# A change to a kernel

A Trainium2 kernel in raw Bass. Each change is traced through the code before it is run; then its result is given, and at the end why.

## The inputs

From the reference program:

~~~python
D_MODEL = 1024
BATCH = 1
SEQ = 1024
DEPTH = 1
DEC_BATCH = 8
DEC_SEQ = 8
PAST_LEN = 1024
PAGE_SIZE = 128
HEAD_DIM = 64
NSA_HEADS = 8
NSA_KV_HEADS = 2
NSA_GROUP = NSA_HEADS // NSA_KV_HEADS
NSA_W = NSA_HEADS * HEAD_DIM
NSA_KV_W = NSA_KV_HEADS * HEAD_DIM
CMP_LEN = 32
CMP_STRIDE = 16
CMP_HID = 128
SLC_BLOCK = 64
SLC_TOPK = 16
WINDOW = 512
RET_HEADS = 4
RET_W = RET_HEADS * HEAD_DIM
RET_CHUNK = 64
MEM_HEADS = 4
MEM_W = MEM_HEADS * HEAD_DIM
N_MEM = 256
MIX_W = NSA_W + RET_W + MEM_W
IN_SIZES = (NSA_W, 2 * NSA_KV_W, 2 * NSA_KV_W, 2 * NSA_KV_W, 3 * NSA_HEADS, NSA_W, RET_W, RET_W, RET_W, RET_W, MEM_W, MEM_W)
IN_W = 2 * NSA_W + 6 * NSA_KV_W + 3 * NSA_HEADS + 4 * RET_W + 2 * MEM_W
Q_BLOCK = 128
ROPE_BASE = 10000.0
EPS = 1e-6
NEG_INF = -1e30
SCALE = HEAD_DIM ** -0.5
kernel_name = 'hymba_nsa_retention_decoder_step'
_drawn_inputs = setup_inputs
def setup_inputs(seed: int = 0) -> dict:
    key = jax.random.key(seed)
    ks = jax.random.split(key, 24)
    f32 = jnp.float32
    nrm = lambda k, s, sc: jax.random.normal(k, s, f32) * sc
    n_pages = PAST_LEN // PAGE_SIZE
    n_used = DEC_BATCH * n_pages
    n_pool = n_used + n_used // 4
    wb = min(WINDOW, PAST_LEN)
    page_table = jax.random.permutation(ks[8], n_pool)[:n_used].reshape(DEC_BATCH, n_pages).astype(jnp.int32)
    return {
        'x_prompt': nrm(ks[0], (BATCH, SEQ, D_MODEL), 1.0),
        'mem_prompt': nrm(ks[1], (BATCH, N_MEM, D_MODEL), 1.0),
        'x_sample': nrm(ks[2], (DEC_BATCH, DEC_SEQ, D_MODEL), 1.0),
        'cache_nsa_cmp': nrm(ks[3], (DEPTH, n_pool, PAGE_SIZE, 2, NSA_KV_HEADS, HEAD_DIM), 1.0),
        'cache_nsa_slc': nrm(ks[4], (DEPTH, n_pool, PAGE_SIZE, 2, NSA_KV_HEADS, HEAD_DIM), 1.0),
        'cache_nsa_win': nrm(ks[5], (DEPTH, DEC_BATCH, wb, 2, NSA_KV_HEADS, HEAD_DIM), 1.0),
        'state_ret': nrm(ks[6], (DEPTH, DEC_BATCH, RET_HEADS, HEAD_DIM, HEAD_DIM), 1.0),
        'cache_mem': nrm(ks[7], (DEPTH, DEC_BATCH, N_MEM, 2, MEM_HEADS, HEAD_DIM), 1.0),
        'page_table': page_table,
        'ln_mix': 1.0 + nrm(ks[9], (DEPTH, D_MODEL), 0.05),
        'w_in': nrm(ks[10], (DEPTH, D_MODEL, IN_W), D_MODEL ** -0.5),
        'cmp_pe': nrm(ks[11], (DEPTH, 2, CMP_LEN, HEAD_DIM), 0.1),
        'cmp_w1': nrm(ks[12], (DEPTH, 2, CMP_LEN * HEAD_DIM, CMP_HID), (CMP_LEN * HEAD_DIM) ** -0.5),
        'cmp_b1': nrm(ks[13], (DEPTH, 2, CMP_HID), 0.02),
        'cmp_w2': nrm(ks[14], (DEPTH, 2, CMP_HID, HEAD_DIM), CMP_HID ** -0.5),
        'ret_gn': 1.0 + nrm(ks[15], (DEPTH, RET_W), 0.05),
        'ln_mem': 1.0 + nrm(ks[16], (DEPTH, D_MODEL), 0.05),
        'w_mem_kv': nrm(ks[17], (DEPTH, D_MODEL, 2 * MEM_W), D_MODEL ** -0.5),
        'w_out': nrm(ks[18], (DEPTH, MIX_W, D_MODEL), MIX_W ** -0.5),
        'ln_final': 1.0 + nrm(ks[19], (D_MODEL,), 0.05),
    }
def setup_inputs(seed=0):
    import zlib
    import numpy as np
    out = dict(_drawn_inputs(seed))
    spreads = {}
    factors = {'cache_nsa_cmp': 2.764,
     'cache_nsa_slc': 4.878,
     'cmp_pe': 5.637,
     'cmp_b1': 8.0,
     'ret_gn': 4.299,
     'cache_mem': 3.24}
    for name, (base, spread) in spreads.items():
        noise = np.random.default_rng([zlib.crc32(name.encode()), seed]).standard_normal(out[name].shape)
        drawn = base * np.exp(spread * noise) if base else spread * noise
        out[name] = jnp.asarray(drawn.astype(out[name].dtype))
    for name, factor in factors.items():
        out[name] = (out[name] * factor).astype(out[name].dtype)
    return out
~~~

## The kernel

This version passes the check below. Parts that the changes do not touch are left out, as marked.

~~~python
import numpy as np
import concourse.bass as bass
from concourse import mybir
F32 = mybir.dt.float32
F32R = mybir.dt.float32r
BF16 = mybir.dt.bfloat16
I32 = mybir.dt.int32
ALU = mybir.AluOpType
ACT = mybir.ActivationFunctionType
AX = mybir.AxisListType
D = 1024
T = 1024
NDB, DS = 8, 8
NS_TOK = NDB * DS
# ... lines 15 to 17 left out
QT = T // 128
NT = QT + 1
NM = 256
WIN = 512
# ... lines 22 to 78 left out
NEAR_W = 128 + 896 + 128
class Region:
    def __init__(self, nc, at, tag):
        self.nc, self.at, self.tag = nc, at, tag
# ... lines 83 to 98 left out
def build(nc, io):
    BASE = (nc.sbuf_base + 63) // 64 * 64
    LIMIT = nc.sbuf_usable_end
    sem = {}
    def S(name):
        if name not in sem:
            sem[name] = nc.alloc_semaphore(name)
        return sem[name]
    hD = nc.dram_tensor("h_scratch", [T + NS_TOK, INW], F32, kind="Internal").ap()
# ... lines 108 to 124 left out
    ident = fix("ident", [128, 128])
    cmpb = fix("cmpb", [128, 112], BF16)
# ... lines 127 to 139 left out
    HST = 4
# ... lines 141 to 151 left out
    psum = nc.alloc_psum_tensor("psum", [128, 8 * 512], F32)
# ... lines 153 to 199 left out
    NNB = 6
# ... lines 201 to 203 left out
    rp = Region(nc, arena, "p_")
    split_at = rp.at
    QA = [rp(f"QA{i}", [128, 12, 128], F32R) for i in range(2)]
# ... lines 207 to 215 left out
    nb = rp("nb", [128, NNB])
    rw = rp("rw", [128, 2, 8])
    zt = [rp(f"zt{i}", [128, D]) for i in range(2)]
    gt = [rp(f"gt{i}", [128, 24]) for i in range(2)]
    pt_at = rp.at
    PTs = [rp(f"PT{i}", [128, 512]) for i in range(NPT0)]
    assert rp.at >= z_at, (rp.at, z_at)
    qd1_at = rp.at
    qd1 = rp("qd1", [128, 12, 128])
    mraw = nc.alloc_sbuf_tensor_at("pk_mraw", [128, M_W], F32, offset=qd1_at)
    assert 4 * M_W <= rp.at - qd1_at
    qd0_at = rp.at
    qd = [rp("qd0", [128, 12, 128]), qd1]
    near_at = rp.at
    near = nc.alloc_sbuf_tensor_at("p_near", [128, 2 * (NEAR_W - 320)], BF16, offset=near_at)
    rp.at += 2 * NEAR_W
    cmpb0 = rp("cmpb0", [128, 64], BF16)
    ks_at = rp.at
    KS = rp("KS", [128, 2, T], F32R)
# ... lines 235 to 240 stand in the diff
    Ktok = rk("Ktok", [128, 2, QT, 128])
    Kmt = rk("Kmt", [128, 2, 256])
    PTs += [rp(f"PT{i}", [128, 512]) for i in range(NPT0, NPT)]
    OT = rp("OT", [128, 384])
    Oi = [rp(f"Oi{i}", [128, 6, HD]) for i in range(2)]
    assert rk.at <= rp.at <= LIMIT, (rk.at, rp.at, LIMIT)
    ru = Region(nc, BASE, "s_")
    sg_at = ru.at
    SG = ru("SG", [128, 2, NPG, 256])
    MK = nc.alloc_sbuf_tensor_at("s_MK", [128, 4, 2, 512], F32, offset=sg_at)
    wg_at = ru.at
    WG = ru("WG", [128, 2, 4, 256])
    ru.at = wg_at + 4 * 2 * 512 * 4
    MKs = [MK, nc.alloc_sbuf_tensor_at("s_MK2", [128, 4, 2, 512], F32, offset=wg_at)]
    kt_at = ru.at
    KTs = ru("KTs", [128, 2, PAST])
    KTm = nc.alloc_sbuf_tensor_at("s_KTm", [128, 4, 2, NM], F32, offset=kt_at)
    KTw = ru("KTw", [128, 2, WIN])
    KTn = ru("KTn", [128, 2, NS_TOK])
    QP = ru("QP", [128, NDB, 64])
    QM = ru("QM", [128, 2, NDB, 32])
    PC = ru("PC", [128, 64])
    pw_at = ru.at
    PW = ru("PW", [128, WIN + 64])
    PM = nc.alloc_sbuf_tensor_at("s_PM", [128, NM], F32, offset=pw_at)
    ps_at = ru.at
    PSl = ru("PSl", [128, PAST + 64])
    qT = nc.alloc_sbuf_tensor_at("s_qT", [128, 512], F32, offset=ps_at)
    pts_at = ru.at
    PTS = ru("PTS", [128, 15, 128])
# ... lines 271 to 273 left out
    assert rq.at <= ru.at
    PTM = ru("PTM", [128, 2, 128])
    kvn = ru("kvn", [128, 512])
    csum = ru("csum", [128, 128])
    cblk = ru("cblk", [128, 14])
    OMs = ru("OMs", [128, 2, HD])
    OSp = [ru(f"OSp{i}", [128, 3, HD]) for i in range(2)]
    pp = ru("pp", [128, 64])
    sc = ru("sc", [128, 2, 14])
    sel = ru("sel", [128, 16])
    smx, snb, ssm, rs3 = ru("smx", [128, 10]), ru("snb", [128, 8]), ru("ssm", [128, 10]), ru("rs3", [128, 3])
    zs = ru("zs", [NS_TOK, D])
    pt = ru("pt", [1, NDB * NPG], I32)
    gs = ru("gs", [NS_TOK, 24])
# ... lines 288 to 299 stand in the diff
    dxh = [rd(f"xh{i}", [128, KT, 128], F32R) for i in range(2)]
    dxl = [rd(f"xl{i}", [128, KT, 128], F32R) for i in range(2)]
    xr = [rd(f"xr{i}", [128, D]) for i in range(2)]
    assert rd.at <= split_at + 4 * 12 * 128 * 4
    rd = Region(nc, ks_at, "d_")
# ... lines 305 to 310 stand in the diff
    UNITS = [(i, l) for i, g in BLOCKS for l in (range(4 * g, 4 * g + 4) if g < 4 else (16, 17))]
    NV = len(UNITS)
    unit_block = [b for b, (i, g) in enumerate(BLOCKS) for _ in range(4 if g < 4 else 2)]
    last_of_block = {b: v for v, b in enumerate(unit_block)}
    of_tile = {i: [v for v, u in enumerate(UNITS) if u[0] == i] for i in range(QT)}
    by_first = sorted(range(QT), key=lambda i: of_tile[i][0])
    FIRST, SECOND = by_first[0:2]
    TILES = [6, 1, 0, 7, 5, 2, 3, 4]
    par = {i: k % 2 for k, i in enumerate(TILES)}
    rank = {i: k // 2 for k, i in enumerate(TILES)}
    prev = {i: TILES[k - 2] if k >= 2 else None for k, i in enumerate(TILES)}
    later = {i: TILES[k + 2] if k + 2 < QT else None for k, i in enumerate(TILES)}
    q_rank = {i: k - 1 for k, i in enumerate(by_first)}
    gate_rank = {i: k for k, i in enumerate(TILES[0:2] + sorted(TILES[2:], key=lambda i: of_tile[prev[i]][-1]))}
# ... lines 325 to 327 left out
    sm_before = [sum(per_unit(l) for _, l in UNITS[:v]) for v in range(NV)]
# ... lines 329 to 334 left out
    MEM_CHUNKS = (6, 14)
# ... lines 336 to 414 left out
    proj_jobs, b_steps = trunk()
# ... lines 416 to 452 left out
        at = (KT if CHUNKS[e[1]][0] else 0) + k
        return gcol[:, at:at + 1]
    def split_hi(act, e, halves):
        for half in halves:
            m = ring_at[e] + half
            act.wait_ge(S(f"w_in{half}"), 16 * (m // 2 + 1))
            if half == 0 and e[0] == "w" and e[1] >= 2:
                act.wait_ge(S("h_mm"), last_job[e[1] - 2] + 1)
            if half == 0 and e == ("c", 1):
                act.wait_ge(S("x_tr"), 2 * (NT + 2))
            raw, hi, _ = split_views(e, half)
            if e[0] == "w":
                for k in range(4):
                    nc.scalar.activation(hi[:, k], raw[:, k], ACT.Copy, scale=split_gain(e, 4 * half + k)).then_inc(S("w_hi"), 1)
# ... lines 467 to 505 left out
        at = tile_col(n) + (NS_TOK if n > QT and dst is xhi or n == QT and dst is xlo else -NS_TOK if n > QT else 0)
        return (xhi if n == QT else dst)[:, 4 * g:4 * g + 4, at:at + tile_rows(n)]
    def sp_trunk(sp):
# ... lines 509 to 519 left out
        for what, n in b_steps:
# ... lines 521 to 535 left out
            elif what == "load_rc":
                sp.wait_ge(S("c_regroup"), 2 * NIDX)
                sp.dma_start(retc[:], io["c_ret"]).then_inc(S("r_const"), 16)
                sp.dma_start(gnb[:], io["ret_gn"].to_broadcast([128, 256])).then_inc(S("r_const"), 16)
# ... lines 540 to 542 left out
            elif what == "load_r":
                load_r(sp, n)
                if n == 2:
                    sp.wait_ge(S("r_zero"), 2)
                    for i in range(4):
                        pr, par = i // 2, i % 2
                        q = slice(64 * par, 64 * par + 64)
                        sp.dma_start(BDs[q, :, pr, q], io["state_ret"][0, :, 2 * pr + par].rearrange("b d e -> d b e")).then_inc(S("r_state"), 16)
            elif what == "r_bd_out":
                sp.wait_ge(S("r_bd"), QT)
                for par in range(2):
                    q = slice(64 * par, 64 * par + 64)
                    sp.dma_start(io["new_ret_p"][0, 0, par::2].rearrange("h d e -> d h e"), BD[q, :, q]).then_inc(S("r_stout"), 16)
            elif what == "r_s_out":
                sp.wait_ge(S("r_ns"), 4)
                for i in range(4):
                    pr, par = i // 2, i % 2
                    q = slice(64 * par, 64 * par + 64)
                    sp.dma_start(io["new_ret_s"][0, :, 2 * pr + par].rearrange("b d e -> d b e"), BDs[q, :, pr, q]).then_inc(S("r_stout"), 16)
# ... lines 562 to 580 left out
    def load_q(sp, i):
# ... lines 582 to 587 left out
        for j in range(2):
            sp.dma_start(qd[par[i]][64 * j:64 * j + 64], qD[:, 128 * i:128 * i + 128].rearrange("(h d) t -> d h t", d=HD)).then_inc(S(f"p_q{par[i]}"), 16)
    def pool_trunk(pool):
# ... lines 591 to 594 left out
        pool.dma_start(pD[:, :, 0:1], io["page_table"].rearrange("b (p o q) -> (b p) o q", o=1, q=1).to_broadcast([NDB * NPG, NPG, 1]), allow_slow_non_contiguous=True).then_inc(S("row_in"), 16)
# ... lines 596 to 603 left out
        for what, n in b_steps:
            if what == "gather" and n < NDB // 2:
                if n >= 1:
                    pool.wait_ge(S("c_regroup"), 4 * n)
                pool.indirect_dma_start(G[:].rearrange("c p a k d -> c (p a k d)"), None,
                                        io["cache_nsa_cmp"][0].rearrange("o (c p) a k d -> (o c) (p a k d)", p=16),
                                        bass.IndirectOffsetOnAxis(ap=rowi[1][:, n:n + 1], axis=0)).then_inc(S("g_in"), 16)
# ... lines 611 to 620 left out
            elif what == "ev":
# ... lines 622 to 630 left out
                dst = new_mem[128 * (t - NT):128 * (t - NT) + 128, c:c + w] if j in MEM_CHUNKS else hD[128 * t:128 * t + r, c:c + w]
                pool.dma_start(dst, hst[n % HST][0:r, 0:w]).then_inc(S(f"h_out{n % HST}"), 16)
# ... lines 633 to 664 left out
    def rope(pool, ch, n):
# ... lines 666 to 679 left out
        pool.tensor_tensor(o[:, :, 1], rtmp[0:r, 2], rtmp[0:r, 3], ALU.add).then_inc(S("r_rope"), 1)
    def rstd(t):
        return small[0:tile_rows(t), 48 + t:49 + t]
    def pe_trunk(pe):
        def project(q, ks=range(KT)):
# ... lines 685 to 698 left out
            if k == KT - 1:
                l.then_inc(S("h_mm"), 1)
# ... lines 701 to 727 left out
        def second(idx):
# ... lines 729 to 735 left out
            nb = 2 if u < NDB // 2 else 1
# ... lines 737 to 748 left out
        nc.tensor.transpose(bank(7, 2 * KT), graw[:], ident[0:2 * KT, 0:2 * KT]).then_inc(S("gain_tr"), 1)
        for what, n in b_steps:
# ... lines 751 to 777 left out
            elif what == "pe":
                pe.wait_ge(S("c_const"), 64)
                pe.wait_ge(S("x_lo"), 2 * (NT + 2))
                nc.tensor.transpose(bank(7, 32), pe_raw[:], ident[0:32, 0:32]).then_inc(S("c_pe"), 1)
# ... lines 782 to 827 left out
    def act_trunk(act):
        act.dma_start(ident[:], io["c_ident"]).then_inc(S("ident_in"), 16)
# ... lines 830 to 838 left out
        for what, n in b_steps:
# ... lines 840 to 851 left out
            elif what == "rrow":
                act.wait_ge(S("c_kv"), kv_count(NIDX - 1))
                for g in range(2):
                    act.wait_ge(S("rrow_tr"), g + 1)
                    nc.scalar.activation(rrow[:, 512 * g:512 * g + 512], bank(4 + g), ACT.Copy, scale=SCALE).then_inc(S("rrow"), 1)
            elif what in ("split_a", "split_b"):
                split_hi(act, n, (int(what == "split_b"),))
            elif what == "table":
                act.wait_ge(S("r_done"), 2 * NT)
                nc.scalar.activation(small[:, 152:153], ident[:, 0:1], ACT.Exp).then_inc(S("p_table"), 1)
            elif what == "ev" and by_act(proj_jobs[n][0]):
                j, t = proj_jobs[n]
                src, dst = job_out(n), hst[n % HST][0:tile_rows(t)]
                if t == QT:
                    act.wait_ge(S("h_fold"), sum(by_act(k) and u == QT for k, u in proj_jobs[:n + 1]))
                    src = dst[:, 0:w_n[j]]
                else:
                    act.wait_ge(S("h_mm"), n + 1)
# ... lines 870 to 872 left out
                if j == NCH - 1:
                    nc.scalar.activation(dst[:, 0:256], src, ACT.Copy, scale=rstd(t)).then_inc(S("h_evac_act"), 1)
                elif j == 5:
                    nc.scalar.activation(dst[:, 0:256], src[:, 0:256], ACT.Copy, scale=rstd(t)).then_inc(S("h_part"), 1)
                    nc.scalar.activation(dst[:, 256:280], src[:, 256:280], ACT.Sigmoid, scale=rstd(t)).then_inc(S("h_evac_act"), 1)
                else:
                    nc.scalar.activation(dst[:, 0:256], src, ACT.Silu, scale=rstd(t)).then_inc(S("h_evac_act"), 1)
            elif what == "tr":
                if n >= 2:
                    act.wait_ge(S("c_mm"), n - 1)
                if n < 8:
# ... lines 884 to 886 left out
                    dst, src = pe_views(n, cthi)
                    nc.scalar.copy(dst, src).then_inc(S("c_peh"), 1)
                act.wait_ge(S("c_tr"), n + 1)
                dst, src = ct_views(n, cthi)
                nc.scalar.copy(dst, src).then_inc(S("c_hi"), 1)
            elif what == "gelu":
# ... lines 893 to 900 left out
                nc.scalar.activation(hid[n % 2][:, 0:m, 0:63], bank(6, 64 * m).rearrange("p (g c) -> p g c", c=64)[:, :, 0:63],
                                     ACT.Gelu_apprx_tanh, bias=small[:, 64 + v:65 + v]).then_inc(S("c_gelu"), 1)
            elif what == "sec" and n == NIDX - 2:
                act.wait_ge(S("c_l2"), n + 1)
                for kv in range(2):
                    rows = slice(64 * kv, 64 * kv + 64)
                    nc.scalar.copy(KCp[rows, kv, :], psum[rows, 512 * 7:512 * 7 + 64]).then_inc(S("c_kcp_hi"), 1)
# ... lines 908 to 918 left out
            elif what == "qtr":
                act.wait_ge(S("p_q0"), 32)
                act.wait_ge(S("w_split"), 2 * len(ring))
                nc.scalar.copy(QA[0][:, 4 * n:4 * n + 4, :], qd[0][:, 4 * n:4 * n + 4, :]).then_inc(S("q0_hi"), 1)
            elif what == "ktr":
                act.wait_ge(S("p_ktr"), n + 1)
                for kv in range(2):
                    hv, _, src = k_views(n, kv)
                    nc.scalar.copy(hv, src).then_inc(S("p_khi"), 1)
    def dve_trunk(dve):
# ... lines 929 to 934 left out
        def keep(idx):
# ... lines 936 to 944 left out
            else:
                dve.wait_ge(S("c_kcp_hi"), 2)
                nc.vector.tensor_tensor(KCp[64:128, 0, :], psum[0:64, 512 * 7:512 * 7 + 64], KCp[0:64, 0, :].bitcast(F32), ALU.subtract).then_inc(S("c_kv"), 1)
# ... lines 948 to 950 left out
        for what, n in b_steps:
            if what == "ss":
                r = tile_rows(n)
                dve.wait_ge(S("x_ss"), n + 1)
                nc.vector.tensor_scalar(small[0:r, 16 + n:17 + n], small[0:r, n:n + 1], 1.0 / D, EPS, ALU.mult, ALU.add).then_inc(S("x_ms"), 1)
# ... lines 956 to 968 left out
            elif what == "ev" and proj_jobs[n][1] == QT:
                j = proj_jobs[n][0]
                dve.wait_ge(S("h_mm"), n + 1)
                if n >= HST:
                    dve.wait_ge(S(f"h_out{n % HST}"), 16 * (n // HST))
                dst, at = hst[n % HST][0:NS_TOK, 0:w_n[j]], 512 * (n % 4)
                ch.step(nc.vector.tensor_copy(dst, psum[NS_TOK:2 * NS_TOK, at:at + w_n[j]]))
                if by_act(j):
                    nc.vector.tensor_tensor(dst, dst, job_out(n), ALU.add).then_inc(S("h_fold"), 1)
                else:
                    ch.step(nc.vector.tensor_tensor(dst, dst, job_out(n), ALU.add))
                    nc.vector.tensor_scalar(dst, dst, rstd(QT), None, ALU.mult).then_inc(S("h_evac_dve"), 1)
            elif what == "ev" and not by_act(proj_jobs[n][0]):
                j, t = proj_jobs[n]
                dve.wait_ge(S("h_mm"), n + 1)
                if n >= HST:
                    dve.wait_ge(S(f"h_out{n % HST}"), 16 * (n // HST))
                dst = hst[n % HST][0:tile_rows(t), 0:w_n[j]]
                if turned(j, t):
                    _, tok = turned_parts(j, t)
                    dve.wait_ge(S("rrow"), 2)
                    nc.vector.tensor_tensor(dst, job_out(n), rrow[:, tok:tok + 256], ALU.mult).then_inc(S("h_evac_dve"), 1)
                else:
                    nc.vector.tensor_scalar(dst, job_out(n), rstd(t), None, ALU.mult).then_inc(S("h_evac_dve"), 1)
            elif what == "tr":
                dve.wait_ge(S("c_hi"), n + 1)
                if n < 8:
                    dst, src = pe_views(n, ctlo)
                    hv, _ = pe_views(n, cthi)
                    nc.vector.tensor_tensor(dst, src, hv.bitcast(F32), ALU.subtract).then_inc(S("c_pel"), 1)
                dst, src = ct_views(n, ctlo)
                hv, _ = ct_views(n, cthi)
                nc.vector.tensor_tensor(dst, src, hv.bitcast(F32), ALU.subtract).then_inc(S("c_lo"), 1)
# ... lines 1002 to 1004 left out
            elif what == "gelu":
                u, v = item(n)
                if u == 0:
                    dve.wait_ge(S("c_mm"), 4 * n + 4)
                    nc.vector.tensor_tensor(small[:, 64 + v:65 + v], psum[:, 512 * 6 + 256:512 * 6 + 257], b1[:, v:v + 1], ALU.add).then_inc(S("c_bias"), 1)
# ... lines 1010 to 1028 left out
            elif what == "qlo":
                dve.wait_ge(S("q0_hi"), n + 1)
                dve.wait_ge(S("h_mm"), last_job[NCH - 2] + 1)
                nc.vector.tensor_tensor(QB[0][:, 4 * n:4 * n + 4, :], qd[0][:, 4 * n:4 * n + 4, :], QA[0][:, 4 * n:4 * n + 4, :].bitcast(F32), ALU.subtract).then_inc(S("q0_lo"), 1)
            elif what == "maskb":
# ... lines 1034 to 1038 left out
                nc.vector.tensor_copy(cmpb[:], mraw[:, 320:432]).then_inc(S("p_maskb"), 1)
# ... lines 1040 to 1099 left out
    class retention_dve:
# ... lines 1101 to 1120 left out
        def norm(self, n):
# ... lines 1122 to 1129 left out
            nc.vector.tensor_tensor(oc, o, mu.rearrange("p (h o) -> p h o", o=1).to_broadcast([r, 4, HD]), ALU.subtract).then_inc(S("r_o"), 1)
# ... lines 1131 to 1161 left out
        def finish(self):
            dve, ch = self.dve, self.ch
            v, sd, rs = small[:, 80:116], small[:, 116:152], small[:, 116:152]
            nc.vector.tensor_scalar(v, v, 1.0 / HD, EPS, ALU.mult, ALU.add).then_inc(S("r_ve"), 1)
# ... lines 1166 to 1168 left out
            for n in range(NT):
# ... lines 1170 to 1172 left out
                nc.vector.tensor_tensor(oc, oc, rs[0:r, 4 * n:4 * n + 4].rearrange("p (h o) -> p h o", o=1).to_broadcast([r, 4, HD]), ALU.mult).then_inc(S("r_done"), 1)
# ... lines 1174 to 1190 left out
    def softmaxes(v):
        i, l = UNITS[v]
        base, at = 1024 * ((v + 1) % 2), sm_before[v]
        if l >= 16:
            m = l - 16
            return [(at + j, 24 + 2 * m + j, 3, 2 * m + j, 0, NM, [(base + 512 * j, NM)], 256 * j) for j in range(2)]
        g, j = l // 4, l % 2
        h, k0 = g + 4 * j, 0 if l % 4 < 2 else max(0, i - WIN // 128)
        n = 128 * (i + 1 - k0)
        halves = [(base, n)] if n <= 512 else [(base, n // 2), (base + 512, n // 2)]
        if l % 4 < 2:
            return [(at, 6 * g + j, 0, h, 0, n, halves, 0)]
        if k0 == 0:
            halves = [(base + NC, n)] if n + NC <= 512 else [(base + NC, n // 2), (base + 512 + NC, n // 2)]
            c_at = base
        else:
            c_at = base + 512 + (n // 2 if i == QT - 1 else 448)
        return [(at, 6 * g + 2 + j, 1, h, k0, n, halves, 0), (at + 1, 6 * g + 4 + j, 2, h, 0, 64, [(c_at, NC)], 640)]
# ... lines 1209 to 1224 left out
        for _, _, b, h, _, _, views, _ in softmaxes(v):
# ... lines 1226 to 1248 left out
    def schedule():
        chunks, steps, waiting, outs = [], [], [], []
        act_of, turn, ranks = [], [0], {}
        def add(c):
            kind = c[0]
            copied = kind in ("p", "mk", "mt", "kt", "st")
            act_of.append(turn[0] % 2 == 0 if copied else kind == "sw")
            turn[0] += copied
            chunks.append(c)
            steps.append(("t", len(chunks) - 1))
# ... lines 1259 to 1270 left out
        def pv():
# ... lines 1272 to 1274 left out
            a, k, _ = chunks[pair[1]][2][-1]
# ... lines 1276 to 1378 left out
    def s_view(s):
        at, n = s[6][0]
        if len(s[6]) == 1:
            return psum[:, at:at + n]
        return psum[:, at:at + 1024].rearrange("p (a b) -> p a b", a=2)[:, :, 0:n]
# ... lines 1384 to 1403 left out
    def y_out(n, jj):
        t = D_ORDER[n]
        dst = io["y_prompt"][0, 128 * t:128 * t + 128, :] if t < QT else io["y_sample"].rearrange("b s d -> (b s) d")
        return dst if jj is None else dst[:, 512 * jj:512 * jj + 512]
    def sp_attend(sp):
        load_q(sp, SECOND)
        wait_stored(sp, len(proj_jobs) - 1)
# ... lines 1411 to 1437 left out
        for what, n in p_steps:
# ... lines 1439 to 1451 left out
                    sp.dma_start(on_s[DS * b:DS * b + DS], oD[64 * b:64 * b + 64, :].rearrange("(h s) (r d) -> s h r d", s=DS, d=HD)).then_inc(S("on_in"), 16)
                    sp.dma_start(om_s[DS * b:DS * b + DS], omD[32 * b:32 * b + 32, :].rearrange("(h s) d -> s h d", s=DS)).then_inc(S("on_in"), 16)
            elif what == "load_w":
                if n == 0:
                    sp.wait_ge(S("p_tr"), place["sv", NPAIR - 1] + 1)
                if n >= 2:
                    sp.wait_ge(S("dw_split"), 2 * (n - 1))
                sp.dma_start(dwraw[n % 2][:], wo_src[n // 2][:, 4 * (n % 2):4 * (n % 2) + 4, :]).then_inc(S(f"dw_in{n % 2}"), 16)
            elif what == "load_m":
                t = D_ORDER[n]
# ... lines 1462 to 1468 stand in the diff
                sp.dma_start(mt[n % 2][0:tile_rows(t)], mD[128 * t:128 * t + tile_rows(t), :]).then_inc(S(f"d_m{n % 2}"), 16)
            elif what == "load_x":
# ... lines 1471 to 1476 stand in the diff
            elif what == "y" and n == NT - 1:
                sp.wait_ge(S("d_y"), 2 * n + 2)
                sp.dma_start(y_out(n, 1), y_half(yo, n, 1)).then_inc(S("y_last"), 16)
        for i in range(2):
            sp.wait_ge(S(f"y_out{i}"), 16 * len(range(i, NT - 1, 2)))
        sp.wait_ge(S("y_last"), 32)
    def s_prob(k, w):
        if k < 8:
            return PSl[:, 128 * k:128 * k + w]
# ... lines 1486 to 1488 left out
    def pe_attend(pe, finish):
        pe.wait_ge(S("p_klo"), 10)
        wait_evac(pe, max(q for q, (j, _) in enumerate(proj_jobs) if not by_act(j)))
        last = len(proj_jobs) - 1
        assert last % 4 == 0 and all(by_act(j) for j, _ in proj_jobs[last - 3:])
        pe.wait_ge(S("vc_zero"), 1)
        pe.wait_ge(S("p_kw"), 2)
        def qk(v):
            i, l = UNITS[v]
            if v < 2:
                wait_evac(pe, last - 1 + v)
            if v == 0:
                pe.wait_ge(S("q0_lo"), 3)
            elif v == of_tile[i][0] and i != FIRST:
                pe.wait_ge(S("p_qs"), 3 * q_rank[i] + 2)
            elif l == 16 and i != FIRST:
# ... lines 1505 to 1513 stand in the diff
            for par in range(2):
                l = nc.tensor.matmul(out[64 * par:64 * par + 64], QP[:, 2 * p + par, :], keys(par), start=True, stop=True, skip_group_check=True)
            return l
        def transposes(c):
            kind = p_chunks[c]
            if c >= 3:
                wait_chunk_read(pe, c - 3)
            o = bank(4 + c % 3)
            if kind[0] == "p":
                _, v, tiles = kind
                sms = softmaxes(v)
                pe.wait_ge(S("p_exp"), sm_count(v) - len(sms) + 1 + tiles[-1][0])
                if v in (2, 3):
                    pe.wait_ge(S("p_zero"), 2)
                for j, (a, k, w) in enumerate(tiles):
                    at = sms[a][7] + 128 * k
                    l = nc.tensor.transpose(o[0:w, 128 * j:128 * j + 128], P[v % 2][:, at:at + w], ident[:])
            elif kind[0] == "o":
                n = kind[1]
                pe.wait_ge(S("p_ot"), n + 1)
                for j in range((numbers(BLOCKS[n][1]).stop - numbers(BLOCKS[n][1]).start) // 2):
                    l = nc.tensor.transpose(o[:, 128 * j:128 * j + 128], OT[:, 128 * j:128 * j + 128], ident[:])
            elif kind[0] == "x":
                _, d, part = kind
# ... lines 1538 to 1573 left out
            elif kind[0] == "kt":
                _, p, k = kind
# ... lines 1576 to 1595 left out
            elif kind[0] == "ss":
                _, p, a = kind
                wait_chunks_read(pe, [place["kt", p, a], place["kt", p, a + 2]])
                l = pair_scores(o, p, lambda par: KTs[:, par, 512 * a:512 * a + 512])
            elif kind[0] == "st":
                _, p, part = kind
# ... lines 1602 to 1624 left out
        def pv(pair):
# ... lines 1626 to 1636 left out
            for m in range(len(sides[0])):
                for j in range(2):
# ... lines 1639 to 1641 left out
                    _, num, b, h, k0, keys = softmaxes(vj)[a][0:6]
# ... lines 1643 to 1681 left out
    def pt_copy(eng, copy, c, sem):
# ... lines 1683 to 1685 left out
        if r < NPT0:
            for b in range(HST):
                if hst_at + 4 * WMAX * b < pt_at + 2048 * (r + 1) and pt_at + 2048 * r < hst_at + 4 * WMAX * (b + 1):
                    eng.wait_ge(S(f"h_out{b}"), 16 * len(range(b, len(proj_jobs), HST)))
# ... lines 1690 to 1692 left out
    def sample_copy(eng, copy, c, sem):
# ... lines 1694 to 1702 left out
        elif kind[0] == "sw":
            copy(PW[:, 0:WIN], src).then_inc(sem, 1)
# ... lines 1705 to 1708 left out
    def split_dst(c, lo):
        _, i, part = p_chunks[c]
# ... lines 1711 to 1718 left out
    kv_copies = [(io["new_cmp_p"][0, 0].rearrange("t a k d -> t (a k d)"), kv_rows(C_KVC)),
                 (io["new_slc_p"][0, 0].rearrange("t a k d -> t (a k d)"), kv_rows(C_KVS)),
                 (io["new_win_p"][0, 0].rearrange("t a k d -> t (a k d)"), kv_rows(C_KVW)[T - WIN:T]),
                 (io["new_cmp_s"][0].rearrange("b t a k d -> (b t) (a k d)"), kv_new(C_KVC)),
                 (io["new_slc_s"][0].rearrange("b t a k d -> (b t) (a k d)"), kv_new(C_KVS)),
                 (io["new_win_s"][0, :, WIN - DS:WIN].rearrange("b t a k d -> b t (a k d)"), kv_new(C_KVW).rearrange("(b t) n -> b t n", b=NDB))]
    def act_attend(act):
        act.wait_ge(S("h_mm"), len(proj_jobs))
        def sample_exp(p, j):
            act.wait_ge(S("s_nb"), 3 * p + j + 1)
            dst = (PC[:, 0:63], PW[:], PSl[:])[j]
            nc.scalar.activation(dst, dst, ACT.Exp, bias=snb[:, 4 + j:5 + j], scale=SCALE, accum_out=ssm[:, 4 + j:5 + j]).then_inc(S("s_exp"), 1)
        for what, n in p_steps:
            if what == "sm":
                v, (i, l) = n, UNITS[n]
                if v >= 2:
                    act.wait_ge(S("p_tr"), last_chunk[v - 2] + 1)
                if v == of_tile[i][0] and prev[i] is not None:
                    wait_norm(act, last_block[prev[i]])
                if v < 2 and i > 4:
                    act.wait_ge(S("p_zero"), 2)
                act.wait_ge(S("p_nb"), sm_count(v))
                for s in softmaxes(v):
                    g = s[0]
# ... lines 1743 to 1749 stand in the diff
                if kind[0] == "x":
                    act.wait_ge(S("p_tr"), n + 1)
                    if kind[1] < 2:
                        act.wait_ge(S("p_qk"), NV)
                    else:
                        act.wait_ge(S("d_mm"), 2 * (kind[1] - 1))
                    nc.scalar.copy(split_dst(n, False), split_src(n)).then_inc(S("p_shi"), 1)
                elif chunk_act(n):
                    if kind[0] == "p":
# ... lines 1759 to 1767 left out
            elif what == "copy_win":
                act.dma_start(io["new_win_s"][0, :, 0:WIN - DS].rearrange("b t a k d -> b (t a k d)").rearrange("b (c e) -> b c e", c=16),
                              io["cache_nsa_win"][0, :, DS:WIN].rearrange("b t a k d -> b (t a k d)").rearrange("b (c e) -> b c e", c=16)).then_inc(S("out_done"), 16)
            elif what == "copy_kv":
                if n == 0:
                    wait_stored(act, len(proj_jobs) - 1)
                act.dma_start(*kv_copies[n]).then_inc(S("out_done"), 16)
            elif what == "me":
                act.wait_ge(S("m_nb"), n + 1)
                nc.scalar.activation(PM[:], PM[:], ACT.Exp, bias=snb[:, n:n + 1], scale=SCALE, accum_out=ssm[:, n:n + 1]).then_inc(S("m_exp"), 1)
# ... lines 1778 to 1787 left out
            elif what == "y":
# ... lines 1789 to 1796 left out
                if n == NT - 1:
                    act.wait_ge(S("d_y"), 2 * n + 1)
                    act.wait_ge(S("y_rs"), 1)
                    nc.scalar.activation(y_half(yo, n, 0), y_half(yo, n, 0), ACT.Copy, scale=small[0:r, 48 + n:49 + n]).then_inc(S("y_fin"), 1)
                    act.wait_ge(S("y_fin"), 1)
                    act.dma_start(y_out(n, 0), y_half(yo, n, 0)).then_inc(S("y_last"), 16)
    def dve_attend(dve):
        ch = Link(dve, S("p_dve"))
        dve.wait_ge(S("h_mm"), len(proj_jobs))
        dve.wait_ge(S("p_maskb"), 1)
        def maxima(v):
            dve.wait_ge(S("p_qk"), v + 1)
            for s in softmaxes(v):
# ... lines 1810 to 1822 stand in the diff
                wait_norm(dve, n - 2)
            ch.step(nc.vector.reciprocal(w, ssum[:, par[i], us]))
            dve.wait_ge(S("p_gw"), gate_rank[i] + 1)
            nc.vector.scalar_tensor_tensor(out=w, in0=w, scalar=1e30, in1=gw[:, par[i], us], op0=ALU.min, op1=ALU.mult).then_inc(S("p_rw"), 1)
        def normalize(c):
            n = p_chunks[c][1]
            us = numbers(BLOCKS[n][1])
            n_g = us.stop - us.start
            w = rw[:, n % 2, 0:n_g]
            dve.wait_ge(S("p_tr"), c + 1)
# ... lines 1833 to 1835 left out
            nc.vector.tensor_tensor(Oi[n % 2][:, 0:n_g, :], bank(4 + c % 3, n_g * HD).rearrange("p (u d) -> p u d", d=HD),
                                    w.rearrange("p (u o) -> p u o", o=1).to_broadcast([128, n_g, HD]), ALU.mult).then_inc(S("pt_dve"), 1)
        def sample_top(j, of, count, sem):
            ch.step(nc.vector.tensor_reduce(out=smx[:, j:j + 1], in_=of, op=ALU.max, axis=AX.X))
            nc.vector.tensor_scalar(snb[:, j:j + 1], smx[:, j:j + 1], -SCALE, None, ALU.mult).then_inc(S(sem), 1)
            dve.wait_ge(S(sem), count)
        def sample_chunk(c):
# ... lines 1843 to 1851 left out
            elif kind[0] == "mv":
# ... lines 1853 to 1859 left out
                nc.vector.scalar_tensor_tensor(out=t, in0=oh[:, 3], scalar=colc[:, 9:10], in1=t, op0=ALU.mult, op1=ALU.add).then_inc(S("pt_dve"), 1)
                wait_chunk_read(dve, c)
                nc.vector.tensor_scalar(t, t, ssm[:, 2 + g:3 + g], None, ALU.mult).then_inc(S("m_o"), 1)
            elif kind[0] == "sc":
# ... lines 1864 to 1867 left out
                nc.vector.tensor_tensor(PW[:, WIN:WIN + 64], o[:, 128:192], m, ALU.add).then_inc(S("pt_dve"), 1)
# ... lines 1869 to 1877 left out
            elif kind[0] == "ss":
                a = kind[2]
                nc.vector.tensor_tensor(PSl[:, 512 * a:512 * a + 512].rearrange("p (n c) -> p n c", c=64), o.rearrange("p (n c) -> p n c", c=64),
                                        sel[:, 8 * a:8 * a + 8].rearrange("p (n o) -> p n o", o=1).to_broadcast([128, 8, 64]), ALU.add).then_inc(S("pt_dve"), 1)
            else:
# ... lines 1883 to 1891 left out
                nc.vector.scalar_tensor_tensor(out=t[:], in0=oh[:, :, 1], scalar=colc[:, 5:6], in1=t[:], op0=ALU.mult, op1=ALU.add).then_inc(S("pt_dve"), 1)
                wait_chunk_read(dve, c)
                nc.vector.tensor_tensor(t[:], t[:], rs3[:].rearrange("p (r o) -> p r o", o=1).to_broadcast([128, 3, HD]), ALU.mult).then_inc(S("s_o"), 1)
        for what, n in p_steps:
# ... lines 1896 to 1938 left out
                nc.vector.tensor_tensor(dwlo[m // 2][:, ks], dwraw[m % 2][:, 2 * (n % 2):2 * (n % 2) + 2], dwhi[m // 2][:, ks].bitcast(F32), ALU.subtract).then_inc(S("dw_split"), 1)
            elif what == "y":
                r = tile_rows(D_ORDER[n])
                if n == 0:
                    dve.wait_ge(S("d_const"), 16)
                v, v0 = small[0:r, 16 + n:17 + n], small[0:r, 96 + n:97 + n]
                for jj in range(2):
# ... lines 1946 to 1952 left out
                    nc.vector.tensor_tensor(y_half(yt, n, jj), psum[0:r, o:o + 512], x, ALU.add).then_inc(S("d_sum"), 1)
                dve.wait_ge(S("d_ss"), 2 * n + 1)
                ch.step(nc.vector.tensor_scalar(v0, small[0:r, n:n + 1], 1.0 / D, EPS, ALU.mult, ALU.add))
                if n == NT - 1:
                    nc.vector.tensor_tensor(y_half(yo, n, 0), y_half(yt, n, 0), gf[0:r, 0:512], ALU.mult).then_inc(S("d_y"), 1)
                dve.wait_ge(S("d_ss"), 2 * n + 2)
                nc.vector.scalar_tensor_tensor(out=v, in0=small[0:r, 80 + n:81 + n], scalar=1.0 / D, in1=v0, op0=ALU.mult, op1=ALU.add).then_inc(S("d_ms"), 1)
# ... lines 1960 to 1975 left out
    def pool_mix_group(pool, ch, n):
# ... lines 1977 to 1979 left out
        if g == 0:
            pool.wait_ge(S(f"p_z{par[i]}"), 48 * (rank[i] + 1))
# ... lines 1982 to 1990 left out
    def pool_gates(pool, i):
        pool.wait_ge(S(f"p_g{par[i]}"), 16 * (rank[i] + 1))
# ... lines 1993 to 1999 left out
    def pool_attend(pool):
        ch = Link(pool, S("p_pool"))
        pool.wait_ge(S("h_mm"), len(proj_jobs))
        for i in range(2):
            pool.memset(P[i][:, 704:768], 0.0).then_inc(S("p_zero"), 1)
        wait_stored(pool, len(proj_jobs) - 1)
        def load_z(i):
            rows = slice(128 * i, 128 * i + 128)
            if prev[i] is not None:
                pool.wait_ge(S(f"p_mxo{par[i]}"), 16 * rank[i])
            pool.dma_start(gt[par[i]][:], hD[rows, C_G:C_G + 24]).then_inc(S(f"p_g{par[i]}"), 16)
            for o, c, n in ((0, C_ZN, 512), (512, C_ZR, 256), (768, C_ZM, 256)):
                pool.dma_start(zt[par[i]][:, o:o + n], hD[rows, c:c + n]).then_inc(S(f"p_z{par[i]}"), 16)
# ... lines 2013 to 2028 left out
        for what, n in p_steps:
            if what == "q":
                i, part = n
                split = 3 * q_rank[i] + part + 1
                pool.wait_ge(S(f"p_q{par[i]}"), 32 * (rank[i] + 1))
# ... lines 2034 to 2037 left out
                pool.tensor_copy(QA[par[i]][:, to, :], raw).then_inc(S("p_qh"), 1)
                pool.wait_ge(S("p_qh"), 3 * q_rank[i] + part + 1)
                pool.tensor_tensor(QB[par[i]][:, to, :], raw, QA[par[i]][:, to, :].bitcast(F32), ALU.subtract).then_inc(S("p_qs"), 1)
# ... lines 2041 to 2056 left out
            elif what == "norm":
# ... lines 2058 to 2060 left out
                if n == last_block[i]:
                    pool.wait_ge(S("p_mix"), n + 1)
                    pool.dma_start(mD[128 * i:128 * i + 128, :], zt[par[i]][:]).then_inc(S(f"p_mxo{par[i]}"), 16)
# ... lines 2064 to 2078 left out
    with nc.Block() as block:
        @block.sync
        def _(sp):
# ... lines 2082 to 2086 left out
        def _(pe):
            pe_attend(pe, pe_trunk(pe))
        @block.scalar
        def _(act):
# ... lines 2091 to 2093 left out
        def _(dve):
# ... lines 2095 to 2097 left out
        def _(pool):
# ... lines 2099 to 2106 left out
def kernel(**inputs):
# ... lines 2108 to 2110 left out
    arrays, io = {}, {}
    for name, a in {**inputs, **constants()}.items():
        a = np.ascontiguousarray(a)
        arrays[f"in_{name}"] = a
        io[name] = nc.dram_tensor(f"in_{name}", a.shape, mybir.dt.from_np(a.dtype), kind="ExternalInput").ap()
    for name, shape in _OUTS:
        io[name] = nc.dram_tensor(f"out_{name}", shape, F32, kind="ExternalOutput").ap()
# ... lines 2118 to 2120 left out
~~~

## The check

Each version is built for the chip and then run in the instruction-level simulator with its race detector on. The run must end, and the outputs must be finite and agree with the reference within bounds. A version can fail by a data race, a semaphore race, a deadlock, NaN or inf, wrong values, a read of memory that it has not written, or a refusal by the build. The simulator fills memory that was never written with NaN and refuses most reads of bytes that still belong to an earlier tile.

## Change 1, to the kernel above

~~~diff
--- before.py
+++ after.py
@@ -235,6 +235,7 @@
     KW = rp("KW", [128, 2, NC + T + NC], F32R)
     v_at = rp.at
     V = rp("V", [128, 2, QT, 128])
+    km_at = rp.at
     KM = rp("KM", [128, 4, NM], F32R)
     VM = rp("VM", [128, 2, 256])
     rk = Region(nc, rp.at, "pk_")
@@ -288,12 +289,13 @@
     cnew = ru("cnew", [128, 4 * 64 + 8])
     on_s = ru("on_s", [NS_TOK, 8, 3, HD])
     om_s = ru("om_s", [NS_TOK, 4, HD])
+    identb = ru("identb", [128, 128], BF16)
     assert ru.at <= ident_at, (ru.at, ident_at)
     rd = Region(nc, BASE, "d_")
     dwraw = [rd(f"wraw{i}", [128, 4, 512]) for i in range(2)]
     dwhi = [rd(f"whi{i}", [128, KT, 512], F32R) for i in range(2)]
     dwlo = [rd(f"wlo{i}", [128, KT, 512], F32R) for i in range(2)]
-    gf = rd("gf", [128, D])
+    gf = nc.alloc_sbuf_tensor_at("d_gf", [128, D], F32, offset=km_at)
     assert rd.at <= ident_at, (rd.at, ident_at)
     mt = [nc.alloc_sbuf_tensor_at(f"d_mt{i}", [128, D], F32, offset=at) for i, at in enumerate((qd0_at, qd1_at))]
     rd = Region(nc, split_at, "d_")
@@ -305,6 +307,7 @@
     yt = [rd(f"yt{i}", [128, D]) for i in range(2)]
     yo = [rd(f"yo{i}", [128, D]) for i in range(2)]
     assert rd.at <= v_at
+    BY_PE = (4, 3)
     NG = 5
     PAIRS = [(6, 1), (7, 0), (5, 2), (4, 3)]
     BLOCKS = [(pair[j], g) for pair in PAIRS for j, g in ((0, 0), (0, 1), (1, 0), (1, 1), (0, 2), (1, 2), (1, 3), (1, 4), (0, 3), (0, 4))]
@@ -1462,7 +1465,6 @@
                 if n == 0:
                     sp.wait_ge(S("p_qs"), 3 * (QT - 1))
                     sp.wait_ge(S("s_mxo"), 16)
-                    sp.dma_start(gf[:], io["ln_final"].rearrange("(o n) -> o n", o=1).to_broadcast([128, D])).then_inc(S("d_const"), 16)
                 if n >= 2:
                     sp.wait_ge(S("p_tr"), x_last[n - 2] + 1)
                 sp.wait_ge(*mix_done(t))
@@ -1471,6 +1473,7 @@
                 t = D_ORDER[n]
                 if n == 0:
                     sp.wait_ge(S("p_qk"), NV)
+                    sp.dma_start(gf[:], io["ln_final"].rearrange("(o n) -> o n", o=1).to_broadcast([128, D])).then_inc(S("d_const"), 16)
                 if n >= 2:
                     sp.wait_ge(S("d_sum"), 2 * (n - 1))
                 sp.dma_start(xr[n % 2][0:tile_rows(t)], x_rows[t]).then_inc(S(f"d_x{n % 2}"), 16)
@@ -1505,9 +1508,25 @@
                 pe.wait_ge(S("p_qs"), 3 * q_rank[i] + 3)
             if v >= 2:
                 pe.wait_ge(S("p_exp"), sm_count(v - 2))
+            masked = set()
+            if i in BY_PE:
+                if v == min(u for u in range(NV) if UNITS[u][0] in BY_PE):
+                    pe.wait_ge(S("identb"), 1)
+                for _, _, b, h, k0, n, views, _ in softmaxes(v):
+                    for a, (at, w) in enumerate(views):
+                        if b == 2:
+                            om, m = psum[:, at:at + w], cmpb[:, 56 - 8 * i:120 - 8 * i]
+                        elif b == 1 and i >= WIN // 128 and a == 0:
+                            om, m = psum[:, at:at + 128], near[:, 0:128]
+                        elif b < 2 and a == len(views) - 1:
+                            om, m = psum[:, at + w - 128:at + w], near[:, NEAR_W - 128:NEAR_W]
+                        else:
+                            continue
+                        nc.tensor.matmul(om, identb[:], m, start=at // 512 not in masked, stop=False, skip_group_check=True)
+                        masked.add(at // 512)
             for at, w, k, hq in score_parts(v):
                 o = psum[:, at:at + w]
-                nc.tensor.matmul(o, QA[par[i]][:, hq, :], k, start=True, stop=False, skip_group_check=True)
+                nc.tensor.matmul(o, QA[par[i]][:, hq, :], k, start=at // 512 not in masked, stop=False, skip_group_check=True)
                 l = nc.tensor.matmul(o, QB[par[i]][:, hq, :], k, start=False, stop=True, skip_group_check=True)
             l.then_inc(S("p_qk"), 1)
         def pair_scores(out, p, keys):
@@ -1743,7 +1762,7 @@
                     dst = P[v % 2][:, s[7]:s[7] + s[5]]
                     if len(s[6]) == 2:
                         dst = dst.rearrange("p (a b) -> p a b", a=2)
-                    nc.scalar.activation(dst, s_view(s), ACT.Exp, bias=nb[:, g % NNB:g % NNB + 1], scale=1.0 if s[2] == 3 else -1.0,
+                    nc.scalar.activation(dst, s_view(s), ACT.Exp, bias=nb[:, g % NNB:g % NNB + 1], scale=1.0 if s[2] == 3 or i in BY_PE else -1.0,
                                          accum_out=ssum[:, par[i], s[1]:s[1] + 1]).then_inc(S("p_exp"), 1)
             elif what == "t":
                 kind = p_chunks[n]
@@ -1810,13 +1829,16 @@
                 g = s[0]
                 if g >= NNB:
                     dve.wait_ge(S("p_exp"), g - NNB + 1)
-                if s[2] == 3:
-                    nc.vector.tensor_reduce(out=nb[:, g % NNB:g % NNB + 1], in_=s_view(s), op=ALU.max, axis=AX.X, negate=True).then_inc(S("p_nb"), 1)
+                if s[2] == 3 or UNITS[v][0] in BY_PE:
+                    nc.vector.tensor_reduce(out=nb[:, g % NNB:g % NNB + 1], in_=s_view(s), op=ALU.max, axis=AX.X if len(s[6]) == 1 else AX.XY, negate=True).then_inc(S("p_nb"), 1)
                 else:
                     nc.vector.tensor_tensor_reduce(out=s_view(s), in0=s_view(s), in1=mask_view(v, s), scale=-1.0, scalar=3.0e38, op0=ALU.add, op1=ALU.min,
                                                    accum_out=nb[:, g % NNB:g % NNB + 1]).then_inc(S("p_nb"), 1)
         def weights(n):
             i, us = BLOCKS[n][0], numbers(BLOCKS[n][1])
+            if n == 2:
+                dve.wait_ge(S("h_mm"), len(proj_jobs))
+                nc.vector.tensor_copy(identb[:], ident[:]).then_inc(S("identb"), 1)
             w = rw[:, n % 2, 0:us.stop - us.start]
             dve.wait_ge(S("p_exp"), sm_count(last_of_block[n]))
             if n >= 2:
~~~

### Trace

1. The diff, hunk by hunk.
 - `km_at = rp.at` records the address of `KM`.
 - `identb` [128,128] BF16 (256 bytes per partition) joins the end of the `s_` region.
 - `gf` leaves the end of the first `d_` region and is placed at `km_at`.
 - `BY_PE = (4, 3)` names two query tiles.
 - The `gf` load moves from `load_m` n=0 to `load_x` n=0, semaphore `d_const`.
 - `qk` adds mask matmuls from `identb`, `near` and `cmpb` into the score banks, and makes `start` of the score matmuls depend on `masked`.
 - The Exp scale becomes 1.0 for tiles 4 and 3.
 - `maxima` uses a negated max `tensor_reduce` there, with `AX.XY` for two views.
 - `weights(2)` writes `identb` and increments semaphore `identb`.

2. Space. `KM` is 4*256*4 = 4096 bytes and `gf` is 1024*4 = 4096 bytes, so the overlay is exact and neither `VM` nor `V` is touched. `yt`/`yo` end by `v_at`, below it. The first `d_` region is now 2*8192 + 4*16384 = 81920. The passing code had 86016 including `gf`, and its assert held, so `ident_at - BASE` is at least 86016.
 - The `s_` region: SG and WG 32768; KTs, KTw, KTn 12800; QP, QM, PC 4352; PW 2304; PSl 4352; PTS, PTM 8704. That gives 65280.
 - kvn, csum, cblk, OMs, OSp, pp, sc, sel and the small statistics add about 5.2 KB. zs, pt and gs add about 4.4 KB; cnew 1056, on_s 6144, om_s 1024. The sum is near 83.2 KB (about 83200 bytes), and 83450 with `identb`. That is over 2 KB below 86016, so the assert holds.

3. Does the output stage overwrite `identb` while PE still needs it? `identb` begins near byte 83200 and `dwlo[1]` ends at 81920. `gf` used to cover that place and no longer does. Nothing printed in the attention or output stage overlaps it.

4. What else held the `identb` bytes earlier? They belong to the area that the trunk used. The copy is preceded by `dve.wait_ge(S("h_mm"), len(proj_jobs))`, which means every projection matmul has completed, hence every read of the weight ring. The trunk's full layout is left out, so other residents cannot be enumerated. No printed line puts one there.

5. Is `ident` loaded before DVE reads it? ACT issues the DMA with `ident_in`. PE transposes with `ident` in the trunk, and DVE has waited for the last `h_mm`, which follows them. The load is ordered before by that chain. A cast from F32 to BF16 in SBUF is legal on VectorE, and 0 and 1 are exact.

6. Does `gf` arrive over live keys? `KM` is read by the l >= 16 score units, in `qk`. The moved DMA follows `sp.wait_ge(S("p_qk"), NV)`, incremented by the last matmul of each unit. Matmuls complete in program order, so all these reads are over. The reader side keeps `dve.wait_ge(S("d_const"), 16)` at `y` n=0. `load_x` n=0 itself needs only `p_qk` = NV, and `y` already needs its tile. The DMA is not behind anything that waits for `d_const`. This closes.

7. Deadlock over `identb`? `BLOCKS` has ten blocks for each pair and (4, 3) is the fourth pair, so the first such unit is in block 30. `weights(2)` belongs to block 2 and waits on `p_exp` of that block. PE's wait stands in front of a unit far later. The count is one increment and a wait for 1. No cycle.

8. Are `near` and `cmpb` ready when PE reads them? `dve_attend` starts with `dve.wait_ge(S("p_maskb"), 1)`, before the `identb` copy, and PE waits for `identb`. So PE has everything DVE had when it read the masks. Later overlays: `mt` lies on `qd0`/`qd1` with 4096 of 6144 bytes each, and `xh`/`xl` lie over `QA`/`QB`. `near` follows `qd0` and is not reached; `cmpb` is in the fixed area.

9. Mask positions for tile 4. Slice unit: n=640, views (base,320),(base+512,320). View 0 gets nothing, view 1 gets `near[:, 1024:1152]` at base+704..832, the causal tile. Window unit: k0 = 0, n=640, n+NC>512 with NC = 64 (the pair's compressed count is 64), views (base+64,320),(base+576,320). View 0 gets `near[:, 0:128]` at base+64..192, the oldest tile, and view 1 gets the causal tile at base+768..896. Compressed: base..base+64 gets `cmpb[:, 24:88]`.
 Tile 3: slice n=512, one view, causal at base+384. Window i < 4: view 0 nothing, view 1 (base+576,256) causal at base+704..832. Compressed `cmpb[:, 32:96]`. The slices stay inside 112 columns. The allocation `2 * (NEAR_W - 320)` fits a view of columns 0:320 and 832:1152, so the first and last 128 columns are indeed the two edge masks and the middle is neutral. Memory units have b=3 and fall to `continue`.

10. Written bits. Window unit of tile 4: the mask at base+64 uses start=True, clearing the whole bank's bits on all four quadrants, then sets 64..192. The causal mask starts the second bank. The compressed mask, last, sees its bank in `masked`, uses start=False, and overwrites since its bits are clear. Score matmuls use start=False in both banks: they add where a mask stands and overwrite elsewhere, as the Trainium skill's PSUM page gives for matmuls without `first_mm`. QB then adds everywhere. Would a second `start=True` in one bank wipe mask bits? Both places use `at // 512 not in masked`, so none follows. In the slice unit of tile 4 the first bank is unmasked and its score starts with True as before.
 `score_parts` is left out; two parts overlapping in columns would now add, but nothing printed shows such an overlap. A part beginning at a view's start and the compressed columns at base are disjoint.

11. Matmul legality: both mask operands are BF16, 128 partitions, at most 128 columns, output F32 in one bank. The score pass is F32R into the same F32 bank. 0 times a finite mask is 0, so no NaN arises unless a mask is infinite; its value is left out. The old op kept the negated sum under a 3e38 min, consistent with finite values.

12. Bank reuse: the mask matmuls stand after `pe.wait_ge(S("p_exp"), sm_count(v - 2))`, so the former unit's exp, and through it the max, are over. The other unit uses the other two banks.

13. Signs. Formerly the view held -(s+mask), the accumulator its minimum, which is -max, and Exp took scale -1. Now the view holds s+mask, `negate=True` gives -max, Exp takes 1.0. Same result. With two views, [128,2,n] reduced over `AX.XY` gives [128,1]; one view uses `AX.X`. DVE no longer writes the bank, and ACT still waits for `p_nb` at `sm_count(v)`. The `nb` slot guard stays. In `act_attend`, `i` comes from `v, (i, l) = n, UNITS[n]` in that same branch.

14. Weighing: no fault was found. The riskiest access is the start=False score matmul landing partly on mask columns and partly on clear ones, closed by `start=at // 512 not in masked` together with the per-column bits. Remaining doubt lies in the unseen `score_parts` and the trunk occupant of the `identb` bytes. The forecast is a pass.

Verdict before the run: it passes the check (chance of passing: 82 in 100).

### Result

The version passed the check. It also gave the right result on a Trainium2 chip.

## Why change 1 passed

A near version failed with a data race:

~~~text
RaceCondition: Single-core race (core 0)
WRITE(d_wlo1_196) without proper synchronization with prior op READ(s_identb_188) which is PE instruction #6030, but this WRITE is only synchronized with PE instructions through #6015.
Prior Instruction I-8907 :  PE Matmult wait:S[p_exp]>=214 out=[dt.float32@psum_set+704:[[4096, 128], [1, 128]]] in=[dt.bfloat16@p_near_137_set+1024:[[1664, 128], [1, 128]], dt.bfloat16@s_identb_188_set:[[128, 128], [1, 128]]] start_tensor_calc=True stop_tensor_calc=False tile_size=(128, 128) tile_position=(0, 0) 
[cut]
~~~

From that version to this one:

~~~diff
--- before.py
+++ after.py
@@ -236,4 +236,5 @@
     v_at = rp.at
     V = rp("V", [128, 2, QT, 128])
+    km_at = rp.at
     KM = rp("KM", [128, 4, NM], F32R)
     VM = rp("VM", [128, 2, 256])
@@ -287,7 +288,7 @@
     gs = ru("gs", [NS_TOK, 24])
     cnew = ru("cnew", [128, 4 * 64 + 8])
-    identb = ru("identb", [128, 128], BF16)
     on_s = ru("on_s", [NS_TOK, 8, 3, HD])
     om_s = ru("om_s", [NS_TOK, 4, HD])
+    identb = ru("identb", [128, 128], BF16)
     assert ru.at <= ident_at, (ru.at, ident_at)
     rd = Region(nc, BASE, "d_")
@@ -295,5 +296,5 @@
     dwhi = [rd(f"whi{i}", [128, KT, 512], F32R) for i in range(2)]
     dwlo = [rd(f"wlo{i}", [128, KT, 512], F32R) for i in range(2)]
-    gf = rd("gf", [128, D])
+    gf = nc.alloc_sbuf_tensor_at("d_gf", [128, D], F32, offset=km_at)
     assert rd.at <= ident_at, (rd.at, ident_at)
     mt = [nc.alloc_sbuf_tensor_at(f"d_mt{i}", [128, D], F32, offset=at) for i, at in enumerate((qd0_at, qd1_at))]
@@ -1465,5 +1466,4 @@
                     sp.wait_ge(S("p_qs"), 3 * (QT - 1))
                     sp.wait_ge(S("s_mxo"), 16)
-                    sp.dma_start(gf[:], io["ln_final"].rearrange("(o n) -> o n", o=1).to_broadcast([128, D])).then_inc(S("d_const"), 16)
                 if n >= 2:
                     sp.wait_ge(S("p_tr"), x_last[n - 2] + 1)
@@ -1474,4 +1474,5 @@
                 if n == 0:
                     sp.wait_ge(S("p_qk"), NV)
+                    sp.dma_start(gf[:], io["ln_final"].rearrange("(o n) -> o n", o=1).to_broadcast([128, D])).then_inc(S("d_const"), 16)
                 if n >= 2:
                     sp.wait_ge(S("d_sum"), 2 * (n - 1))
~~~

The weak point is where `identb` lies. PE reads it in the mask matmuls of tiles 4 and 3, late in attention, while the output stage already splits weights into `dwlo`: `load_w` n == 0 waits only for `place["sv", NPAIR - 1]`, a sample chunk, not for the last `p_qk`.

Summing printed shapes without padding, `cnew` ends at byte 76004 past `BASE`. In the near version `identb` started there, inside `dwlo[1]`, bytes 65536 to 81920. Its message names exactly that: WRITE `d_wlo1` against READ `s_identb` by PE #6030, with the write synchronized only through #6015. The matmul reads `near` at +1024 and writes psum+704, a causal mask.

Here `identb` comes after `on_s` and `om_s`, at 83172 to 83428, past 81920. That place had been `gf`'s (81920 to 86016), so `gf` goes to `km_at`. Its load is now behind `sp.wait_ge(S("p_qk"), NV)`, after all score matmuls, the printed use of keys. The rule, from the message and code: a write needs a wait covering every earlier read of those bytes by another engine; for `identb` and `dwlo[1]` here, disjoint bytes need none.

The trace in hindsight. Step 3 decided it, with step 6 for `gf`: `identb` begins past 81920 and `gf` left that place. Step 2's "83450 with `identb`" recounts to 83428 from unpadded shapes, still 2588 bytes below 86016. The other mask columns, bank offsets and block 30 recount correctly; the message's psum+704 and `near` +1024 agree with step 9. Step 4 rested on the left-out trunk layout, step 6 on unseen key reads, step 10 on the left-out `score_parts`, step 11 on unseen mask values. The pass settles these for the simulator, and the chip run gave the right result too. The trace did not say that `load_w` runs ahead of the last score matmuls, which makes the placement essential.

To carry over. When a new constant is placed in an overlaid region and read late, compute its byte range against each later overlay, and check that any buffer moved to make room is loaded behind a wait covering the last reader of its new place.
